# A change to a kernel

A Trainium2 kernel in raw Bass. Each change is traced through the code before it is run; then its result is given, and at the end why.

## The inputs

From the reference program:

~~~python
D_MODEL = 2048
BATCH = 1
SEQ = 256
DEPTH = 1
CHUNK = 64
Q_BLOCK = 128
FOX_HEADS = 8
FOX_HEAD_DIM = 128
FOX_WIDTH = FOX_HEADS * FOX_HEAD_DIM
HG_HEADS = 8
HG_KEY_DIM = 128
HG_VAL_DIM = 128
HG_KW = HG_HEADS * HG_KEY_DIM
HG_VW = HG_HEADS * HG_VAL_DIM
PEER_HEADS = 8
PEER_NKEYS = 128
PEER_EXPERTS = PEER_NKEYS * PEER_NKEYS
PEER_DKEY = 256
PEER_HALF = PEER_DKEY // 2
PEER_TOPK = 16
PEER_TOK_BLOCK = 128
EPS = 1e-6
SPLIT_SIZES = (FOX_WIDTH, FOX_WIDTH, FOX_WIDTH, FOX_HEADS,
               HG_KW, HG_KW, HG_VW, HG_VW,
               D_MODEL, D_MODEL)
N_IN = sum(SPLIT_SIZES)
kernel_name = "fox_hgrn2_peer_gated_hybrid"
_drawn_inputs = setup_inputs
def setup_inputs(seed: int = 0) -> dict:
    key = jax.random.key(seed)
    ks = jax.random.split(key, 16)
    f32 = jnp.float32
    nrm = lambda k, shape, s: (jax.random.normal(k, shape, f32) * s)
    return {
        "x": nrm(ks[0], (BATCH, SEQ, D_MODEL), 1.0),
        "norm1_g": 1.0 + nrm(ks[1], (DEPTH, D_MODEL), 0.02),
        "w_in": nrm(ks[2], (DEPTH, D_MODEL, N_IN), D_MODEL ** -0.5),
        "fox_f_bias": 2.0 + nrm(ks[3], (DEPTH, FOX_HEADS), 0.1),
        "hg_lb_logits": nrm(ks[4], (DEPTH + 1, HG_KW), 0.1),
        "hg_norm_g": 1.0 + nrm(ks[5], (DEPTH, HG_VW), 0.02),
        "w_a_up": nrm(ks[6], (DEPTH, FOX_WIDTH, D_MODEL), FOX_WIDTH ** -0.5),
        "w_b_up": nrm(ks[7], (DEPTH, HG_VW, D_MODEL), HG_VW ** -0.5),
        "w_o": nrm(ks[8], (DEPTH, D_MODEL, D_MODEL), D_MODEL ** -0.5),
        "norm2_g": 1.0 + nrm(ks[9], (DEPTH, D_MODEL), 0.02),
        "peer_wq": nrm(ks[10], (DEPTH, D_MODEL, PEER_HEADS * PEER_DKEY), D_MODEL ** -0.5),
        "peer_keys": nrm(ks[11], (DEPTH, PEER_HEADS, 2, PEER_NKEYS, PEER_HALF), PEER_HALF ** -0.5),
        "peer_u": nrm(ks[12], (DEPTH, PEER_EXPERTS, D_MODEL), D_MODEL ** -0.5),
        "peer_v": nrm(ks[13], (DEPTH, PEER_EXPERTS, D_MODEL), (PEER_HEADS * PEER_TOPK) ** -0.5),
        "norm_f_g": 1.0 + nrm(ks[14], (D_MODEL,), 0.02),
    }
def setup_inputs(seed=0):
    import zlib
    import numpy as np
    out = dict(_drawn_inputs(seed))
    spreads = {}
    factors = {'norm1_g': 4.518,
     'fox_f_bias': 3.882,
     'hg_lb_logits': 8.0,
     'hg_norm_g': 21.357,
     'norm2_g': 64.0,
     'norm_f_g': 7.763}
    for name, (base, spread) in spreads.items():
        noise = np.random.default_rng([zlib.crc32(name.encode()), seed]).standard_normal(out[name].shape)
        drawn = base * np.exp(spread * noise) if base else spread * noise
        out[name] = __import__('jax').numpy.asarray(drawn.astype(out[name].dtype))
    for name, factor in factors.items():
        out[name] = (out[name] * factor).astype(out[name].dtype)
    return out
~~~

## The kernel

This version passes the check below. Parts that the changes do not touch are left out, as marked.

~~~python
import numpy as np
import concourse.bass as bass
from concourse import mybir
from contextlib import ExitStack
P = 128
S = 256
NT = S // P
D = 2048
KD = D // P
H = 8
HW = H * P
GW = 512
FB = GW // P
CH = 64
EPS = 1e-6
TOPK = 16
NSEL = H * TOPK
SCALE = float(P) ** -0.5
COL_FQ, COL_FV, COL_FF = 0, 2 * HW, 3 * HW
COL_HQ = COL_FF + H
COL_HI = COL_HQ + 2 * HW
COL_GA = COL_HI + 2 * HW
COL_GB = COL_GA + D
G_HQF, G_HIG, G_FQK, G_FV, G_GA, G_AUP, G_GB, G_WO, G_WQ, G_END = 0, 4, 8, 12, 14, 18, 22, 30, 34, 38
UK = 4
def units_of(g):
    narrow = G_AUP <= g < G_GB or (G_GB <= g < G_WO and (g - G_GB) % 2)
    return (HW if narrow else D) // P // UK
UNIT0 = [sum(units_of(i) for i in range(g)) for g in range(G_END + 1)]
LEVELS = 8
MASKED = LEVELS - 1
SLOTS = 8
GATHERS = NT * NSEL
FOUR = 4
FIRST_FROM = 72
GROUPS = GATHERS // FOUR
ROW_AT = (24, 152, 32, 40, 48, 56, 64, 72, 80, 88)
LAST_TEN = 124
SC = 4
CW = 704
DW = D - CW
VHALF = (slice(0, 768), slice(768, DW))
YHALF = (slice(CW, CW + DW // 2), slice(CW + DW // 2, D))
VPIECES = (((0, 512), (512, 768)), ((768, 1024), (1024, DW)))
VBANKS = ((0, 512), (512, 1024), (1024, DW))
BLOCKS = P
BATCHES = P // SC
CRING = 5
WIDE_FROM = 14 * CRING
RAWS = 3
WHOLE_FROM = 32
PIECES = 4
SPREAD_FROM, SPREAD_TWICE = 35, 57
IJ_GROUP = 45
PAIR_FIRST = 4
GATE_AT = (GROUPS // 2 - 4, GROUPS - 6)
ACT_WEIGHTS = SPREAD_TWICE - SPREAD_FROM
AHEAD_FROM = 47
PLACES = 16
RING = 8
NEG = -1.0e30
TANH_A, TANH_B = 0.7978845608028654, 0.044715
# ... lines 63 to 68 left out
    for pair in range(4):
# ... lines 70 to 76 left out
USES = scratch_uses()
def half_of(name):
    return dict(USES)[name]
def use_number(name):
    half, count = half_of(name), 0
    for other, h in USES:
        count += h == half
        if other == name:
            return count
def on_pool(q):
    return q % FOUR == FOUR - 1 and FOUR <= q < GATHERS - 1
def buffer_of(q):
    if q < FOUR:
        return q
    if q < LAST_TEN:
        return (q - FOUR) % len(ROW_AT)
    return 2 + (q - LAST_TEN) % SLOTS
def uses_before(q, j):
    return sum(buffer_of(p) == j for p in range(q))
def spread(g):
    twice = 2 * max(0, g - SPREAD_TWICE)
    first = max(0, min(g, SPREAD_TWICE) - SPREAD_FROM) + twice
    return range(min(BATCHES, first), min(BATCHES, first + (g >= SPREAD_FROM) + (g >= SPREAD_TWICE)))
def parts(g):
    if g <= PAIR_FIRST:
        return range(2 * max(0, g - 1), 2 * g)
    later = g - PAIR_FIRST - 1
    first = 2 * PAIR_FIRST + later + (later + 3) // 4
    return range(min(56, first), min(56, first + 1 + (later % 4 == 0)))
def maker(n):
    return "act" if n < 12 or n % RING == 3 and n >= PLACES else "pool"
def place(n):
    return n if n < PLACES else n % RING
def last_in_place(n):
    return n - PLACES if n < PLACES + RING else n - RING
def start_at(s):
    return s % CRING if s < WIDE_FROM else (s - WIDE_FROM) % (2 * CRING)
def weights_at(n):
    pair = (n + 1) // 2
    if n < WHOLE_FROM:
        return [(pair, 0), (pair, 1)] if n % 2 else []
    return [(pair, 1 - n % 2)] if WHOLE_FROM < n and pair < BLOCKS // 2 else []
def starts_before(s):
    return [p for p in range(s) if start_at(p) == start_at(s)]
def halves(a, size):
    blocks = a.rearrange("p (n u h) -> p n u h", u=2, h=size // 2)
    return blocks[:, :, 0, :], blocks[:, :, 1, :]
class Chain:
    def __init__(self, engine, sem):
        self.engine, self.sem, self.n, self.turn = engine, sem, 0, 0
    def link(self, instruction):
        self.n += 1
        instruction.then_inc(self.sem, 1)
        self.engine.wait_ge(self.sem, self.n + self.turn)
    def enter(self, i, links):
        self.turn, self.start, self.links = i * links, self.n, links
    def leave(self, turns):
        assert self.n - self.start == self.links, (self.n - self.start, self.links)
        self.n, self.turn = self.start + self.links * turns, 0
def build(nc, x, norm1_g, w_in, fox_f_bias, hg_lb_logits, hg_norm_g, w_a_up, w_b_up, w_o, norm2_g,
          peer_wq, peer_keys, peer_u, v_gather, v_dense, norm_f_g, out):
    fp32, u32, f32r = mybir.dt.float32, mybir.dt.uint32, mybir.dt.float32r
    ALU, ACT, AX = mybir.AluOpType, mybir.ActivationFunctionType, mybir.AxisListType
    ds = bass.ds
    x_d = x.rearrange("b (t p) d -> p (b t) d", p=P)
    out_d = out.rearrange("b (t p) d -> p (b t) d", p=P)
# ... lines 143 to 150 left out
    with ctx:
        def sb(name, shape, dt=fp32):
            return ctx.enter_context(nc.sbuf_tensor(name, shape, dt))
        def sem(name):
            return ctx.enter_context(nc.semaphore(name))
        ident = sb("ident", [P, P])
# ... lines 157 to 164 left out
        stat = sb("stat", [P, 6, 16])
# ... lines 166 to 168 left out
        KB = 256
        arena_at = (nc.sbuf_base + 31) // 32 * 32
        sb("arena", [P, 202 * KB])
        def at(name, kib, shape, dt=fp32):
            return nc.alloc_sbuf_tensor_at(name, [P, *shape], dt, offset=arena_at + int(kib * 1024))
        X = at("X", 0, [NT, D])
# ... lines 175 to 195 left out
        weight_of1 = at("weight_of1", 32, [P, P])
        weight_of = [[at(f"weight_of0_{q}", kib, [P // PIECES, P]) for q, kib in enumerate((16, 128, 144, 168))],
                     [weight_of1[:, q * P // PIECES:(q + 1) * P // PIECES, :] for q in range(PIECES)]]
        v_raw = [at(f"v_raw{n}", kib, [DW]) for n, kib in enumerate((112, 117.25, 105))]
        v_hi = at("v_hi", 184, [2, DW], f32r)
        v_lo = [at(f"v_lo{n}", kib, [DW], f32r) for n, kib in enumerate((160, 40))]
        e_hi, e_lo = at("e_hi", 97, [2, NT, 2 * P], f32r), at("e_lo", 101, [2, NT, 2 * P], f32r)
        gain_f = at("gain_f", 16, [D])
        y_first = at("y_first", 128, [NT, CW])
        starts = [at(f"starts{n}", kib, [CW]) for n, kib in enumerate(
            (122.5, 125.25, 194.5, 197.25, 165.25, 24, 26.75, 29.5, 32.25, 35))]
        ff_room = at("ff_room", 200, [2 * KB])
        room = [0]
        def carve(name, *shape, dt=fp32):
            lo, room[0] = room[0], room[0] + int(np.prod(shape)) * 4
            assert room[0] <= 16 * 1024
            return nc.alloc_sbuf_tensor_at(name, [P, *shape], dt, offset=arena_at + 96 * 1024 + lo)
# ... lines 213 to 219 left out
        def spare(name, *shape, dt=fp32):
            lo, spot[0] = spot[0], spot[0] + int(np.prod(shape)) * 4
            assert spot[0] <= 12 * 1024
            return nc.alloc_sbuf_tensor_at(name, [P, *shape], dt, offset=arena_at + 184 * 1024 + lo)
# ... lines 224 to 253 left out
        acc = ctx.enter_context(nc.psum_tensor("acc", [P, 2, 2 * GW], fp32))
        scr = ctx.enter_context(nc.psum_tensor("scr", [P, 2, 2 * GW], fp32))
        vbank = scr[:, 1, 0:GW]
        scatter_bank = [half[:, n, SC * P:2 * SC * P] for half in (scr, acc) for n in range(2)]
        iota_ps, iota16_ps = vbank[:, 0:P], vbank[:, P:P + TOPK]
        topf_ps = vbank[:, 144:208].rearrange("p (h c k) -> p h c k", h=2, c=2)
        top_second = vbank[:, 208:240].rearrange("p (h k) -> p h k", h=2)
# ... lines 261 to 271 left out
        squared, mean_ready, root_ready, normed = sem("squared"), sem("mean_ready"), sem("root_ready"), sem("normed")
# ... lines 273 to 294 left out
        row_used = [sem(f"row_used{j}") for j in range(len(ROW_AT))]
# ... lines 296 to 298 left out
        a_one, a_dist, a_ready, b_hot_ready, hot_used, scattered = (
            sem("a_one"), sem("a_dist"), [sem("a_ready0"), sem("a_ready1_pool"), sem("a_ready1_act")], sem("b_hot_ready"), sem("hot_used"), sem("scattered"))
        start_landed = [sem(f"start_landed{j}") for j in range(2 * CRING)]
        x_added = sem("x_added")
        v_landed = [sem(f"v_landed{j}") for j in range(RAWS)]
        e_hi_ready, e_ready, v_hi_ready, v_ready, v_used = (
            sem("e_hi_ready"), sem("e_ready"), sem("v_hi_ready"), sem("v_ready"), sem("v_used"))
        first_gained, first_out = sem("first_gained"), sem("first_out")
        y_summed, y_ready, out_done = sem("y_summed"), sem("y_ready"), sem("out_done")
        block = ctx.enter_context(nc.Block())
        @block.sync
        def _(sp):
            sp.dma_start(vec[:, :], hg_lb_logits.rearrange("l (h p) -> (l h) p", p=P)).then_inc(vec_in, 16)
            for t in (1, 0):
                sp.dma_start(X[:, t, :], x_d[:, t, :]).then_inc(x_in[t], 16)
            sp.dma_start(gain1, norm1_g.partition_broadcast(P).rearrange("q l f -> q (l f)")).then_inc(gain1_in, 16)
            def load(src, cols, m, u, wait=True):
                if wait:
                    sp.wait_ge(lo_ready, u - 1)
                    sp.sem_inc(granted_w, 1)
                sp.dma_start(raw[:, m % 2, :, :], src[:, m * UK:(m + 1) * UK, cols]).then_inc(raw_landed[m % 2], 16)
            def load_loop(g0, groups, src, col0):
                n = units_of(g0)
                with sp.Fori(0, groups) as i:
                    for m in range(n):
                        load(src, ds(col0 + i * GW, GW), m, UNIT0[g0] + m + i * n)
            for m in range(4):
                load(w_in_d, slice(COL_HQ, COL_HQ + GW), m, m, wait=m >= 2)
            sp.dma_start(wff[:, :, :], w_in_d[:, :, COL_FF:COL_FF + H]).then_inc(small_in, 16)
            sp.dma_start(ff_bias[:, :], fox_f_bias.rearrange("l h -> h l")).then_inc(small_in, 16)
            load_loop(G_HQF + 1, 3, w_in_d, COL_HQ + GW)
            load_loop(G_HIG, 4, w_in_d, COL_HI)
            load_loop(G_FQK, 4, w_in_d, COL_FQ)
            load_loop(G_FV, 2, w_in_d, COL_FV)
            load_loop(G_GA, 4, w_in_d, COL_GA)
            load_loop(G_AUP, 4, w_a_d, 0)
            with sp.Fori(0, 4) as i:
                for m in range(units_of(G_GB)):
                    load(w_in_d, ds(COL_GB + i * GW, GW), m, UNIT0[G_GB] + m + 6 * i)
                for m in range(units_of(G_GB + 1)):
                    load(w_b_d, ds(i * GW, GW), m, UNIT0[G_GB + 1] + m + 6 * i)
            load_loop(G_WO, 4, w_o_d, 0)
            load_loop(G_WQ, 4, wq_d, 0)
            def load_v(n):
                sp.dma_start(v_raw[n % RAWS][:, :], v_dense[:, n, :]).then_inc(v_landed[n % RAWS], 16)
            sp.wait_ge(hot_used, 2 + BATCHES + 11)
            load_v(0)
            sp.wait_ge(hot_used, 2 + BATCHES + 14)
            load_v(1)
            sp.wait_ge(scattered, 2 + NT * P // SC)
            load_v(2)
            for n in range(RAWS, BLOCKS):
                sp.wait_ge(v_ready, 2 * (n - RAWS) + 2)
                sp.sem_inc(granted_w, 1)
                load_v(n)
            for t in range(NT):
                sp.wait_ge(first_out, t + 1)
                sp.dma_start(out_d[:, t, 0:CW], y_first[:, t, :]).then_inc(out_done, 16)
                for n, cols in enumerate(YHALF):
                    sp.wait_ge(y_ready, 2 * t + n + 1)
                    sp.dma_start(out_d[:, t, cols], X[:, t, cols]).then_inc(out_done, 16)
            sp.wait_ge(out_done, 16 * 3 * NT)
        @block.gpsimd
        def _(pool):
# ... lines 363 to 426 left out
            def product(q):
                j = buffer_of(q)
                pool.wait_ge(row_landed[j], 16 * (uses_before(q, j) + 1))
                g.tensor_tensor(slots[j][:, :], slots[j][:, :], N1[:, q // NSEL, :], ALU.mult).then_inc(product_ready, 1)
            pool.wait_ge(h2_ready, NT)
# ... lines 432 to 437 left out
            for n in range(BATCHES):
                if maker(n) == "pool":
                    if n >= PLACES:
                        pool.wait_ge(hot_used, 2 + BATCHES + last_in_place(n) + 1)
                        pool.sem_inc(granted, 1)
                    elif n == 12:
                        pool.wait_ge(product_ready, sum(map(on_pool, range(GATHERS))))
                    for c in range(SC):
                        last = g.tensor_scalar(hot_a1[place(n)][:, c, :], iota_p, ijT[:, 1, 0, n * SC + c:n * SC + c + 1],
# ... lines 447 to 449 left out
            for s in range(NT * NSEL):
                if s == NSEL:
                    pool.wait_ge(v_used, 2 * P // PIECES)
                    pool.dma_start(gain_f[:, :], norm_f_g.rearrange("(l f) -> l f", l=1).partition_broadcast(P)
                                   .rearrange("q l f -> q (l f)")).then_inc(gain_f_in, 16)
                if s == CRING - 1:
                    pool.wait_ge(scattered, 2 + NT * P // SC)
                j, used = start_at(s), starts_before(s)
                if s == WIDE_FROM + CRING:
                    pool.wait_ge(e_ready, WHOLE_FROM)
                if used:
                    pool.wait_ge(x_added, used[-1] + 1)
                pool.sem_inc(granted, 1)
                pool.indirect_dma_start(starts[j][:, :], None, v_gather[:, :],
# ... lines 464 to 466 left out
        def _(act):
            a = nc.scalar
            def hi(g, m, i=0, per=0):
                u = UNIT0[g] + m
                act.wait_ge(raw_landed[m % 2], (u // 2 + 1) * 16 + i * per * 8)
                if u >= 2 or per:
                    act.wait_ge(unit_done, u - 1 + i * per)
                a.activation(w_hi[:, m % 2, :, :], raw[:, m % 2, :, :], ACT.Copy).then_inc(hi_ready, 1)
            def group(g):
                for m in range(units_of(g)):
                    hi(g, m)
            act.wait_ge(x_in[1], 16)
            a.activation(N1[:, 1, :], X[:, 1, :], ACT.Square, accum_out=stat[:, 0, 1:2]).then_inc(squared, 1)
            act.wait_ge(mean_ready, 1)
            a.activation(stat[:, 2, 0:NT], stat[:, 1, 0:NT], ACT.Sqrt).then_inc(root_ready, 1)
            hi(0, 0)
            def split_hi(name, to, ready):
                half = half_of(name)
                act.wait_ge(scr_ready[half], use_number(name))
                a.activation(to, scr[:, half, :].rearrange("p (k s) -> p k s", k=to.shape[1]),
                             ACT.Copy).then_inc(ready, 1)
            split_hi("h0", hT_hi[:, 0:4, :], h_hi_ready)
            hi(0, 1)
# ... lines 490 to 515 left out
            def decay(lv):
                act.wait_ge(diff_ready, lv + 1)
                a.activation(level[lv % 2], level[lv % 2], ACT.Exp).then_inc(decay_ready, 1)
# ... lines 519 to 550 left out
            def gate_a(n):
                act.wait_ge(unit_done, UNIT0[G_GA + n + 1])
                a.activation(T1[:, n * 2 * GW:(n + 1) * 2 * GW], acc[:, n % 2, :], ACT.Sigmoid).then_inc(ga_ready, 1)
                act.wait_ge(ga_ready, n + 1)
                act.sem_inc(acc_free[n % 2], 1)
# ... lines 556 to 563 left out
            def hi_ya(n):
                act.wait_ge(ya_in, n + 1)
                a.activation(ya_hi[:, 4 * n:4 * n + 4, :], yaT[:, 4 * n:4 * n + 4, :], ACT.Copy).then_inc(ya_hi_ready, 1)
# ... lines 567 to 591 left out
            def hi_merged(n):
                split_hi(f"merged{n}", hT_hi[:, 4 * n:4 * n + 4, :], merged_hi)
# ... lines 594 to 641 left out
            def sum_product(q):
                act.wait_ge(product_ready, sum(map(on_pool, range(q + 1))))
                row = slots[buffer_of(q)][:, :]
                a.activation(row, row, ACT.Copy, accum_out=hid_sum[:, q // NSEL, q % NSEL:q % NSEL + 1]
                             ).then_inc(row_used[buffer_of(q)], 1)
            def gate_curve(t):
                act.wait_ge(shifted, t + 1)
                a.activation(gate[:, :], gate[:, :], ACT.Exp).then_inc(gate_exp, 1)
            def hid_curve(t):
                act.wait_ge(tanh_in, t + 1)
                a.activation(curve, curve, ACT.Tanh).then_inc(tanh_ready, 1)
            def scatter_out(t, n):
                act.wait_ge(hot_used, 2 + t * BATCHES + n + 1)
                src = scatter_bank[n % 4 if t else n % 2].rearrange("p (s a) -> p s a", a=P)
                tokens = slice(n * SC, (n + 1) * SC)
                if t:
                    a.activation(weight_of1[:, :, tokens].rearrange("p a s -> p s a"), src, ACT.Copy
                                 ).then_inc(scattered, 1)
                    return
                for q in range(PIECES):
                    w = P // PIECES
                    to = weight_of[t][q][:, :, tokens].rearrange("p a s -> p s a")
                    last = a.activation(to, src[:, :, q * w:(q + 1) * w], ACT.Copy)
                last.then_inc(scattered, 1)
            def hot_first(t, n):
                if t == 0:
                    act.wait_ge(hot_used, 1 + n)
                elif n >= PLACES:
                    act.wait_ge(hot_used, 2 + BATCHES + last_in_place(n) + 1)
                elif n == RING:
                    act.wait_ge(h_used, 1)
                to = hot_a1[place(n)][:, :, :] if t else hot_a[:, n % 2, :, :]
                for c in range(SC):
                    last = a.activation(to[:, c, :], iota_p, ACT.Abs, scale=-1.0,
                                        bias=ijT[:, t, 0, n * SC + c:n * SC + c + 1])
                last.then_inc(a_dist, 1)
                made[0] += 1
                act.wait_ge(a_dist, made[0])
                last = a.activation(to, to, ACT.Relu, scale=-1.0, bias=1.0)
                if t == 0 and n < ACT_WEIGHTS:
                    last.then_inc(a_one, 1)
                    act.wait_ge(a_one, n + 1)
                    for c in range(SC):
                        last = a.activation(to[:, c, :], to[:, c, :], ACT.Copy,
                                            scale=gateT[:, 0, n * SC + c:n * SC + c + 1])
                last.then_inc(a_ready[2 if t else 0], 1)
# ... lines 688 to 710 left out
            for n in range(BATCHES):
                if n + 6 < BATCHES and n + 6 >= PLACES and maker(n + 6) == "act":
                    hot_first(1, n + 6)
                scatter_out(1, n)
            act.wait_ge(scattered, 2 + NT * P // SC)
            def high_e(pair, t):
                if pair >= 2:
                    act.wait_ge(v_used, 4 * pair - 4)
                q, at0 = 2 * pair // (P // PIECES), 2 * pair % (P // PIECES)
                a.activation(e_hi[:, pair % 2, t, :],
                             weight_of[t][q][:, at0:at0 + 2, :].rearrange("p a s -> p (a s)"), ACT.Copy
                             ).then_inc(e_hi_ready, 1)
            def square_first(t):
                act.wait_ge(x_added, (t + 1) * NSEL)
                a.activation(y_first[:, t, :], X[:, t, 0:CW], ACT.Square, accum_out=stat[:, 5, t:t + 1]
                             ).then_inc(squared, 1)
            high_e(0, 0)
            high_e(0, 1)
            for n in range(BLOCKS):
                act.wait_ge(v_landed[n % RAWS], 16 * (n // RAWS + 1))
                if n >= 2:
                    act.wait_ge(v_used, 2 * (n - 2) + 2)
                a.activation(v_hi[:, n % 2, :], v_raw[n % RAWS][:, :], ACT.Copy).then_inc(v_hi_ready, 1)
                for pair, t in weights_at(n):
                    high_e(pair, t)
                if n == FIRST_FROM:
                    square_first(0)
            square_first(1)
            act.wait_ge(squared, 1 + 4 * NT + NT)
            a.activation(stat[:, 5, 8:8 + NT], stat[:, 5, 0:NT], ACT.Sqrt)
            junk = weight_of[1][0][:, :, :].rearrange("p a s -> p (a s)")[:, 0:DW]
            for t in range(NT):
                act.wait_ge(y_summed, t + 1)
                a.activation(junk, X[:, t, CW:D], ACT.Square, accum_out=stat[:, 5, NT + t:NT + t + 1]
                             ).then_inc(squared, 1)
                act.wait_ge(squared, 1 + 5 * NT + t + 1)
            act.wait_ge(mean_ready, 4)
            a.activation(stat[:, 2, 0:NT], stat[:, 1, 0:NT], ACT.Sqrt).then_inc(root_ready, 1)
            for t in range(NT):
                act.wait_ge(first_gained, t + 1)
# ... lines 751 to 754 left out
        def _(dve):
# ... lines 756 to 762 left out
            def lo(g, m):
                dve.wait_ge(hi_ready, UNIT0[g] + m + 1)
                v.tensor_tensor(w_lo[:, m % 2, :, :], raw[:, m % 2, :, :], w_hi[:, m % 2, :, :].bitcast(fp32),
                                ALU.subtract).then_inc(lo_ready, 1)
            def scratch(name):
                dve.wait_ge(scr_ready[half_of(name)], use_number(name))
                return half_of(name)
            def inverse_root(n, width, count):
                m, root, r, s = (stat[:, k, 0:n] for k in (1, 2, 3, 4))
                v.tensor_scalar(m, stat[:, 0, 0:n], 1.0 / width, EPS, ALU.mult, ALU.add).then_inc(mean_ready, 1)
                dve.wait_ge(root_ready, count)
                link(v.reciprocal(r, root))
                link(v.tensor_tensor(s, r, r, ALU.mult))
                link(v.tensor_tensor(s, s, m, ALU.mult))
                link(v.tensor_scalar(s, s, -0.5, 1.5, ALU.mult, ALU.add))
                link(v.tensor_tensor(r, r, s, ALU.mult))
# ... lines 779 to 797 left out
            def scale_x(part):
                cols = slice(part * D // 2, (part + 1) * D // 2)
                for t in range(NT):
                    v.scalar_tensor_tensor(out=N1[:, t, cols], in0=X[:, t, cols], scalar=stat[:, 3, t:t + 1],
                                           in1=gain1[:, cols], op0=ALU.mult, op1=ALU.mult).then_inc(normed, 1)
# ... lines 803 to 821 left out
            def copy_group(g, to):
                dve.wait_ge(unit_done, UNIT0[g + 1])
                src = acc[:, g % 2, :]
                if len(to.shape) == 3:
                    src = src.rearrange("p (t n) -> p t n", t=NT)
                v.tensor_copy(to, src).then_inc(acc_free[g % 2], 1)
            def copied(g):
                dve.wait_ge(acc_free[g % 2], g // 2 + 2)
                dve.wait_ge(acc_free[1 - g % 2], (g + 1) // 2 + 1)
            def hqf(n):
                copy_group(G_HQF + n, Z1[:, n * 2 * GW:(n + 1) * 2 * GW])
            def hig(n):
                copy_group(G_HIG + n, N1[:, :, n * GW:(n + 1) * GW])
            def fqk(n):
                copy_group(G_FQK + n, Z2[:, n * 2 * GW:(n + 1) * 2 * GW])
# ... lines 837 to 884 left out
            def times(lv):
                dve.wait_ge(decay_ready, lv + 1)
                size = 2 << lv
                (e_lo, e_up), (k_lo, _), (_, q_up) = (halves(b, size) for b in (level[lv % 2], k_hg, q_hg))
                v.tensor_tensor(e_lo, e_lo, k_lo, ALU.mult)
                v.tensor_tensor(e_up, e_up, q_up, ALU.mult).then_inc(level_ready, 1)
# ... lines 891 to 959 left out
            def copy_o(t):
                half = scratch(f"o{t}")
                v.tensor_copy(o_hg[:, t, :], scr[:, half, :]).then_inc(o_ready, 1)
                dve.wait_ge(o_ready, 2 - t)
                dve.sem_inc(scr_free[half], 1)
# ... lines 965 to 991 left out
            def copy_pT(pair):
                half = scratch(f"pT{pair}")
                v.tensor_copy(probT, scr[:, half, :].rearrange("p (b s) -> p b s", b=2)[:, :, 0:384]
                              ).then_inc(pT_ready, 1)
                dve.wait_ge(pT_ready, pair + 1)
                dve.sem_inc(scr_free[half], 1)
# ... lines 998 to 1005 left out
            def lo_ya(n):
                dve.wait_ge(ya_hi_ready, n + 1)
                k = slice(4 * n, 4 * n + 4)
                v.tensor_tensor(ya_lo[:, k, :], yaT[:, k, :], ya_hi[:, k, :].bitcast(fp32),
                                ALU.subtract).then_inc(ya_split, 1)
# ... lines 1011 to 1036 left out
            def times_ya(n):
                dve.wait_ge(unit_done, UNIT0[G_AUP + n + 1])
                dve.wait_ge(ga_ready, n + 1)
                part = T1[:, n * 2 * GW:(n + 1) * 2 * GW]
                v.tensor_tensor(part, part, acc[:, n % 2, :], ALU.mult).then_inc(acc_free[n % 2], 1)
# ... lines 1042 to 1147 left out
            def top_keys(t, u):
                top16(topv[:, u, :], scores[t][:, u, :], topi[:, u, :])
# ... lines 1150 to 1196 left out
            def later_part(n):
                pairs = n // 8 + 1
                select_part(pairs // 4, pairs % 4, n % 8)
            def copy_q(n):
                copy_group(G_WQ + n, T2[:, D + n % 2 * 2 * GW:D + (n % 2 + 1) * 2 * GW])
                copied(G_WQ + n)
                dve.sem_inc(q_copied, 1)
# ... lines 1204 to 1255 left out
            def hot_second(t, n):
                dve.wait_ge(hot_used, max(2 + BATCHES, BATCHES + n) if t else 1 + n)
                to = hot_b1[n % 3] if t else hot_b[:, n % 2, :, :]
                if t == 0 and n < ACT_WEIGHTS:
                    v.tensor_tensor(to, iota_ps.unsqueeze(1).to_broadcast([P, SC, P]),
                                    ijT[:, 0, 1, n * SC:(n + 1) * SC].unsqueeze(2).to_broadcast([P, SC, P]),
                                    ALU.is_equal).then_inc(b_hot_ready, 1)
                    return
                for c in range(SC):
                    token = slice(n * SC + c, n * SC + c + 1)
                    last = v.tensor_scalar(to[:, c, :], iota_p if t else iota_ps, ijT[:, t, 1, token], gateT[:, t, token],
                                           ALU.is_equal, ALU.mult)
                last.then_inc(b_hot_ready, 1)
# ... lines 1269 to 1295 left out
            def copy_ij(t):
                dve.wait_ge(ij_landed, t + 1)
                v.tensor_copy(ijT[:, t, :, :], scr[:, 0, 0:2 * P].rearrange("p (c s) -> p c s", c=2)
                              ).then_inc(ij_ready, 1)
                dve.wait_ge(ij_ready, t + 1)
            def copy_gate(t):
                dve.wait_ge(gate_landed, t + 1)
                v.tensor_copy(gateT[:, t, :], scr[:, 0, 0:P]).then_inc(gateT_ready, 1)
                dve.wait_ge(gateT_ready, t + 1)
# ... lines 1305 to 1331 left out
            copy_gate(1)
            for n in range(BATCHES):
                hot_second(1, n)
            def low_e(pair, t):
                dve.wait_ge(e_hi_ready, 2 * pair + t + 1)
                q, at0 = 2 * pair // (P // PIECES), 2 * pair % (P // PIECES)
                v.tensor_tensor(e_lo[:, pair % 2, t, :],
                                weight_of[t][q][:, at0:at0 + 2, :].rearrange("p a s -> p (a s)"),
                                e_hi[:, pair % 2, t, :].bitcast(fp32), ALU.subtract).then_inc(e_ready, 1)
            def add_start(s):
                t, k = s // NSEL, s % NSEL
                dve.wait_ge(start_landed[start_at(s)], 16 * (len(starts_before(s)) + 1))
                if s:
                    dve.wait_ge(x_added, s)
                v.scalar_tensor_tensor(out=X[:, t, 0:CW], in0=starts[start_at(s)][:, :], scalar=weight[:, t, k:k + 1],
                                       in1=X[:, t, 0:CW], op0=ALU.mult, op1=ALU.add).then_inc(x_added, 1)
            def gain_first(t):
                if t == 0:
                    dve.wait_ge(gain_f_in, 16)
                dve.wait_ge(squared, 1 + 4 * NT + t + 1)
                v.tensor_tensor(y_first[:, t, :], X[:, t, 0:CW], gain_f[:, 0:CW], ALU.mult
                                ).then_inc(first_gained, 1)
            low_e(0, 0)
            low_e(0, 1)
            for n in range(BLOCKS):
                dve.wait_ge(v_hi_ready, n + 1)
                if n < WHOLE_FROM:
                    for c, cols in enumerate(VHALF):
                        if n:
                            dve.wait_ge(v_used, 2 * (n - 1) + c + 1)
                        v.tensor_tensor(v_lo[0][:, cols], v_raw[n % RAWS][:, cols], v_hi[:, n % 2, cols].bitcast(fp32),
                                        ALU.subtract).then_inc(v_ready, 1)
                        add_start(2 * n + c)
                    for pair, t in weights_at(n):
                        low_e(pair, t)
                else:
                    if n == WHOLE_FROM:
                        dve.wait_ge(v_used, 2 * n)
                    elif n > WHOLE_FROM + 1:
                        dve.wait_ge(v_used, 2 * (n - 2) + 2)
                    v.tensor_tensor(v_lo[n % 2][:, :], v_raw[n % RAWS][:, :], v_hi[:, n % 2, :].bitcast(fp32),
                                    ALU.subtract).then_inc(v_ready, 2)
                    add_start(2 * n)
                    for pair, t in weights_at(n):
                        low_e(pair, t)
                    add_start(2 * n + 1)
                if n == FIRST_FROM + 2:
                    gain_first(0)
            dve.wait_ge(x_added, NT * NSEL)
            gain_first(1)
            y = [acc[:, :, :].rearrange("p a n -> p (a n)"), scr[:, :, :].rearrange("p a n -> p (a n)")]
            for t in range(NT):
                dve.wait_ge(v_used, 2 * BLOCKS - 1 + t)
                v.tensor_tensor(X[:, t, CW:D], y[t][:, 0:DW], X[:, t, CW:D], ALU.add).then_inc(y_summed, 1)
            dve.wait_ge(squared, 1 + 5 * NT + NT)
            link(v.tensor_tensor(stat[:, 0, 0:NT], stat[:, 5, 0:NT], stat[:, 5, NT:2 * NT], ALU.add))
            inverse_root(NT, D, 4)
            dve.sem_inc(r_ready, 1)
            for t in range(NT):
                for cols in YHALF:
                    v.scalar_tensor_tensor(out=X[:, t, cols], in0=X[:, t, cols], scalar=stat[:, 3, t:t + 1],
                                           in1=gain_f[:, cols], op0=ALU.mult, op1=ALU.mult).then_inc(y_ready, 1)
        @block.tensor
        def _(pe):
            t_ = nc.tensor
            def enter(name):
                if use_number(name) > 1:
                    pe.wait_ge(scr_free[half_of(name)], use_number(name) - 1)
                return half_of(name)
            def done(name, last):
                last.then_inc(scr_ready[half_of(name)], 1)
# ... lines 1403 to 1474 left out
            def own(u):
                return u * P, u * P
# ... lines 1477 to 1640 left out
            def turn_ij(t):
                if t:
                    pe.wait_ge(gateT_ready, t)
                pe.wait_ge(expert_ready, 4 * t + 4)
                for c in range(2):
                    last = t_.transpose(scr[:, 0, c * P:(c + 1) * P], ij[:, t, c, :], ident[:, :])
                last.then_inc(ij_landed, 1)
            def turn_gate(t):
                pe.wait_ge(ij_ready, t + 1)
                pe.wait_ge(weight_ready, t + 1)
                t_.transpose(scr[:, 0, 0:P], weight[:, t, :], ident[:, :]).then_inc(gate_landed, 1)
            def scatter(t, n):
                pe.wait_ge(scattered, max(2 + BATCHES, BATCHES + n - 1) if t else 1 + n)
                if t == 0:
                    pe.wait_ge(a_ready[0], n + 1)
                else:
                    by = maker(n)
                    pe.wait_ge(a_ready[("pool", "act").index(by) + 1], sum(maker(m) == by for m in range(n + 1)))
                pe.wait_ge(b_hot_ready, t * BATCHES + 1 + n)
                for c in range(SC):
                    last = t_.matmul(scatter_bank[n % 4 if t else n % 2][:, c * P:(c + 1) * P],
                                     hot_b1[n % 3][:, c, :] if t else hot_b[:, n % 2, c, :],
                                     hot_a1[place(n)][:, c, :] if t else hot_a[:, n % 2, c, :],
                                     start=True, stop=True)
                last.then_inc(hot_used, 1)
            pe.wait_ge(scr_free[0], use_number("score2"))
            pe.wait_ge(scr_free[1], use_number("score3"))
# ... lines 1668 to 1670 left out
                if n == spread(IJ_GROUP)[0]:
                    turn_ij(1)
                scatter(0, n)
            turn_gate(1)
            for n in range(BATCHES):
                scatter(1, n)
            pe.wait_ge(scattered, 2 + NT * P // SC)
            for n in range(BLOCKS):
                e_cols = slice(n % 2 * P, (n % 2 + 1) * P)
                def add(t, pieces, low):
                    pe.wait_ge(e_ready, n // 2 * 2 + t + 1)
                    flat = (acc, scr)[t][:, :, :].rearrange("p a n -> p (a n)")
                    eh, el = e_hi[:, n // 2 % 2, t, e_cols], e_lo[:, n // 2 % 2, t, e_cols]
                    for at0, end in pieces:
                        to, cols = flat[:, at0:end], slice(at0, end)
                        clear, stop = n == 0 and at0 % GW == 0, n == BLOCKS - 1
                        t_.matmul(to, eh, v_hi[:, n % 2, cols], start=clear, stop=False, skip_group_check=True)
                        t_.matmul(to, eh, low[:, cols], start=False, stop=False, skip_group_check=True)
                        last = t_.matmul(to, el, v_hi[:, n % 2, cols], start=False, stop=stop, skip_group_check=True)
                    return last
                if n < WHOLE_FROM:
                    for c in range(2):
                        pe.wait_ge(v_ready, 2 * n + c + 1)
                        for t in range(NT):
                            last = add(t, VPIECES[c], v_lo[0])
                        last.then_inc(v_used, 1)
                else:
                    pe.wait_ge(v_ready, 2 * n + 2)
                    for t in range(NT):
                        add(t, VBANKS, v_lo[n % 2]).then_inc(v_used, 1)
_INS = ["x", "norm1_g", "w_in", "fox_f_bias", "hg_lb_logits", "hg_norm_g", "w_a_up", "w_b_up", "w_o", "norm2_g",
        "peer_wq", "peer_keys", "peer_u", "v_gather", "v_dense", "norm_f_g"]
def kernel(**inputs):
    import numpy as np
    import concourse.bacc as bacc
    from concourse.bass_utils import run_bass_kernel_spmd as run
    nc = bacc.Bacc("TRN2", target_bir_lowering=False, num_devices=1)
    laid = dict(inputs)
    peer_v = np.asarray(laid.pop("peer_v"))[0]
    laid["v_gather"] = peer_v[:, 0:CW]
    laid["v_dense"] = peer_v[:, CW:D].reshape(P, P, DW).transpose(1, 0, 2)
    arrays, args = {}, []
    for name in _INS:
        a = np.ascontiguousarray(laid[name])
        arrays[f"in_{name}"] = a
        args.append(nc.dram_tensor(f"in_{name}", a.shape, mybir.dt.from_np(a.dtype), kind="ExternalInput").ap())
    args.append(nc.dram_tensor("out_0", (1, S, D), mybir.dt.float32, kind="ExternalOutput").ap())
    build(nc, *args)
    return run(nc, [arrays], core_ids=[0]).results[0]["out_0"]
~~~

## The check

Each version is built for the chip and then run in the instruction-level simulator with its race detector on. The run must end, and the outputs must be finite and agree with the reference within bounds. A version can fail by a data race, a semaphore race, a deadlock, NaN or inf, wrong values, a read of memory that it has not written, or a refusal by the build. The simulator fills memory that was never written with NaN and refuses most reads of bytes that still belong to an earlier tile. The race detector takes semaphore waits and drains, with what follows from them, as order. Queue order serves between TensorE's matmuls and transposes, except in the row-tile case below; on another engine it does not order a compute instruction's write after an earlier compute instruction's read, whatever the distance. It also counts as data races, when nothing orders them, two engines on one PSUM bank and 32-partition quadrant, reads included; two matmuls from different row tiles of one tiling mode into one bank and quadrant; and two Pool instructions in which different Q7 cores both read or both write the same 16 partitions, the cores being counted from each operand's start partition. A wait on an engine's compute instruction covers its earlier compute instructions. Most reads of SBUF or PSUM bytes last written under another tensor's name are refused, padding included.

## Change 1, to the kernel above

~~~diff
--- before.py
+++ after.py
@@ -39,16 +39,14 @@
 SC = 4
 CW = 704
 DW = D - CW
-VHALF = (slice(0, 768), slice(768, DW))
 YHALF = (slice(CW, CW + DW // 2), slice(CW + DW // 2, D))
-VPIECES = (((0, 512), (512, 768)), ((768, 1024), (1024, DW)))
 VBANKS = ((0, 512), (512, 1024), (1024, DW))
 BLOCKS = P
 BATCHES = P // SC
-CRING = 5
-WIDE_FROM = 14 * CRING
+CRING = 7
+STARTS_AHEAD = 4
+WIDE_FROM = 10 * CRING
 RAWS = 3
-WHOLE_FROM = 32
 PIECES = 4
 SPREAD_FROM, SPREAD_TWICE = 35, 57
 IJ_GROUP = 45
@@ -113,9 +111,7 @@
     return s % CRING if s < WIDE_FROM else (s - WIDE_FROM) % (2 * CRING)
 def weights_at(n):
     pair = (n + 1) // 2
-    if n < WHOLE_FROM:
-        return [(pair, 0), (pair, 1)] if n % 2 else []
-    return [(pair, 1 - n % 2)] if WHOLE_FROM < n and pair < BLOCKS // 2 else []
+    return [(pair, 1 - n % 2)] if 0 < n and pair < BLOCKS // 2 else []
 def starts_before(s):
     return [p for p in range(s) if start_at(p) == start_at(s)]
 def halves(a, size):
@@ -196,14 +192,15 @@
         weight_of1 = at("weight_of1", 32, [P, P])
         weight_of = [[at(f"weight_of0_{q}", kib, [P // PIECES, P]) for q, kib in enumerate((16, 128, 144, 168))],
                      [weight_of1[:, q * P // PIECES:(q + 1) * P // PIECES, :] for q in range(PIECES)]]
-        v_raw = [at(f"v_raw{n}", kib, [DW]) for n, kib in enumerate((112, 117.25, 105))]
+        v_raw = [at(f"v_raw{n}", kib, [DW]) for n, kib in enumerate((112, 117.25, 2.75))]
         v_hi = at("v_hi", 184, [2, DW], f32r)
-        v_lo = [at(f"v_lo{n}", kib, [DW], f32r) for n, kib in enumerate((160, 40))]
+        v_lo = [at(f"v_lo{n}", kib, [DW], f32r) for n, kib in enumerate((160, 10.75))]
         e_hi, e_lo = at("e_hi", 97, [2, NT, 2 * P], f32r), at("e_lo", 101, [2, NT, 2 * P], f32r)
         gain_f = at("gain_f", 16, [D])
         y_first = at("y_first", 128, [NT, CW])
+        y_dense = at("y_dense", 133.5, [NT, DW])
         starts = [at(f"starts{n}", kib, [CW]) for n, kib in enumerate(
-            (122.5, 125.25, 194.5, 197.25, 165.25, 24, 26.75, 29.5, 32.25, 35))]
+            (122.5, 125.25, 194.5, 197.25, 165.25, 105, 107.75, 24, 26.75, 29.5, 32.25, 35, 37.75, 40.5))]
         ff_room = at("ff_room", 200, [2 * KB])
         room = [0]
         def carve(name, *shape, dt=fp32):
@@ -254,7 +251,7 @@
         acc = ctx.enter_context(nc.psum_tensor("acc", [P, 2, 2 * GW], fp32))
         scr = ctx.enter_context(nc.psum_tensor("scr", [P, 2, 2 * GW], fp32))
         vbank = scr[:, 1, 0:GW]
-        scatter_bank = [half[:, n, SC * P:2 * SC * P] for half in (scr, acc) for n in range(2)]
+        scatter_bank = [scr[:, 0, GW:2 * GW], scr[:, 1, GW:2 * GW], vbank, acc[:, 1, GW:2 * GW]]
         iota_ps, iota16_ps = vbank[:, 0:P], vbank[:, P:P + TOPK]
         topf_ps = vbank[:, 144:208].rearrange("p (h c k) -> p h c k", h=2, c=2)
         top_second = vbank[:, 208:240].rearrange("p (h k) -> p h k", h=2)
@@ -299,12 +296,12 @@
         a_one, a_dist, a_ready, b_hot_ready, hot_used, scattered = (
             sem("a_one"), sem("a_dist"), [sem("a_ready0"), sem("a_ready1_pool"), sem("a_ready1_act")], sem("b_hot_ready"), sem("hot_used"), sem("scattered"))
         start_landed = [sem(f"start_landed{j}") for j in range(2 * CRING)]
-        x_added = sem("x_added")
+        x_added, x_summed = sem("x_added"), sem("x_summed")
         v_landed = [sem(f"v_landed{j}") for j in range(RAWS)]
         e_hi_ready, e_ready, v_hi_ready, v_ready, v_used = (
             sem("e_hi_ready"), sem("e_ready"), sem("v_hi_ready"), sem("v_ready"), sem("v_used"))
         first_gained, first_out = sem("first_gained"), sem("first_out")
-        y_summed, y_ready, out_done = sem("y_summed"), sem("y_ready"), sem("out_done")
+        y_gained, y_ready, out_done = sem("y_gained"), sem("y_ready"), sem("out_done")
         block = ctx.enter_context(nc.Block())
         @block.sync
         def _(sp):
@@ -341,22 +338,23 @@
             load_loop(G_WQ, 4, wq_d, 0)
             def load_v(n):
                 sp.dma_start(v_raw[n % RAWS][:, :], v_dense[:, n, :]).then_inc(v_landed[n % RAWS], 16)
+            sp.wait_ge(x_summed, 1)
+            load_v(2)
             sp.wait_ge(hot_used, 2 + BATCHES + 11)
             load_v(0)
             sp.wait_ge(hot_used, 2 + BATCHES + 14)
             load_v(1)
-            sp.wait_ge(scattered, 2 + NT * P // SC)
-            load_v(2)
             for n in range(RAWS, BLOCKS):
                 sp.wait_ge(v_ready, 2 * (n - RAWS) + 2)
                 sp.sem_inc(granted_w, 1)
                 load_v(n)
             for t in range(NT):
+                for n in range(2):
+                    cols = slice(n * DW // 2, (n + 1) * DW // 2)
+                    sp.wait_ge(y_ready, 2 * t + n + 1)
+                    sp.dma_start(out_d[:, t, YHALF[n]], y_dense[:, t, cols]).then_inc(out_done, 16)
                 sp.wait_ge(first_out, t + 1)
                 sp.dma_start(out_d[:, t, 0:CW], y_first[:, t, :]).then_inc(out_done, 16)
-                for n, cols in enumerate(YHALF):
-                    sp.wait_ge(y_ready, 2 * t + n + 1)
-                    sp.dma_start(out_d[:, t, cols], X[:, t, cols]).then_inc(out_done, 16)
             sp.wait_ge(out_done, 16 * 3 * NT)
         @block.gpsimd
         def _(pool):
@@ -452,11 +450,11 @@
                     pool.wait_ge(v_used, 2 * P // PIECES)
                     pool.dma_start(gain_f[:, :], norm_f_g.rearrange("(l f) -> l f", l=1).partition_broadcast(P)
                                    .rearrange("q l f -> q (l f)")).then_inc(gain_f_in, 16)
-                if s == CRING - 1:
+                if s == STARTS_AHEAD:
                     pool.wait_ge(scattered, 2 + NT * P // SC)
                 j, used = start_at(s), starts_before(s)
                 if s == WIDE_FROM + CRING:
-                    pool.wait_ge(e_ready, WHOLE_FROM)
+                    pool.wait_ge(e_ready, P // PIECES)
                 if used:
                     pool.wait_ge(x_added, used[-1] + 1)
                 pool.sem_inc(granted, 1)
@@ -711,7 +709,15 @@
             for n in range(BATCHES):
                 if n + 6 < BATCHES and n + 6 >= PLACES and maker(n + 6) == "act":
                     hot_first(1, n + 6)
-                scatter_out(1, n)
+                if n < BATCHES - 1:
+                    scatter_out(1, n)
+            def high_v(n):
+                act.wait_ge(v_landed[n % RAWS], 16 * (n // RAWS + 1))
+                if n >= 2:
+                    act.wait_ge(v_used, 2 * (n - 2) + 2)
+                a.activation(v_hi[:, n % 2, :], v_raw[n % RAWS][:, :], ACT.Copy).then_inc(v_hi_ready, 1)
+            act.wait_ge(hot_used, 2 + 2 * BATCHES)
+            high_v(0)
             act.wait_ge(scattered, 2 + NT * P // SC)
             def high_e(pair, t):
                 if pair >= 2:
@@ -727,21 +733,20 @@
             high_e(0, 0)
             high_e(0, 1)
             for n in range(BLOCKS):
-                act.wait_ge(v_landed[n % RAWS], 16 * (n // RAWS + 1))
-                if n >= 2:
-                    act.wait_ge(v_used, 2 * (n - 2) + 2)
-                a.activation(v_hi[:, n % 2, :], v_raw[n % RAWS][:, :], ACT.Copy).then_inc(v_hi_ready, 1)
+                if n:
+                    high_v(n)
                 for pair, t in weights_at(n):
                     high_e(pair, t)
                 if n == FIRST_FROM:
                     square_first(0)
+            act.wait_ge(squared, 1 + 4 * NT + 1)
+            a.activation(stat[:, 5, 8:9], stat[:, 5, 0:1], ACT.Sqrt)
             square_first(1)
-            act.wait_ge(squared, 1 + 4 * NT + NT)
-            a.activation(stat[:, 5, 8:8 + NT], stat[:, 5, 0:NT], ACT.Sqrt)
+            y = [acc[:, :, :].rearrange("p a n -> p (a n)"), scr[:, :, :].rearrange("p a n -> p (a n)")]
             junk = weight_of[1][0][:, :, :].rearrange("p a s -> p (a s)")[:, 0:DW]
             for t in range(NT):
-                act.wait_ge(y_summed, t + 1)
-                a.activation(junk, X[:, t, CW:D], ACT.Square, accum_out=stat[:, 5, NT + t:NT + t + 1]
+                act.wait_ge(v_used, 2 * BLOCKS - 1 + t)
+                a.activation(junk, y[t][:, 0:DW], ACT.Square, accum_out=stat[:, 5, NT + t:NT + t + 1]
                              ).then_inc(squared, 1)
                 act.wait_ge(squared, 1 + 5 * NT + t + 1)
             act.wait_ge(mean_ready, 4)
@@ -1332,6 +1337,9 @@
             copy_gate(1)
             for n in range(BATCHES):
                 hot_second(1, n)
+            dve.wait_ge(hot_used, 2 + 2 * BATCHES)
+            v.tensor_copy(weight_of1[:, :, P - SC:P].rearrange("p a s -> p s a"),
+                          scatter_bank[(BATCHES - 1) % 4].rearrange("p (s a) -> p s a", a=P)).then_inc(scattered, 1)
             def low_e(pair, t):
                 dve.wait_ge(e_hi_ready, 2 * pair + t + 1)
                 q, at0 = 2 * pair // (P // PIECES), 2 * pair % (P // PIECES)
@@ -1351,46 +1359,40 @@
                 dve.wait_ge(squared, 1 + 4 * NT + t + 1)
                 v.tensor_tensor(y_first[:, t, :], X[:, t, 0:CW], gain_f[:, 0:CW], ALU.mult
                                 ).then_inc(first_gained, 1)
-            low_e(0, 0)
-            low_e(0, 1)
             for n in range(BLOCKS):
                 dve.wait_ge(v_hi_ready, n + 1)
-                if n < WHOLE_FROM:
-                    for c, cols in enumerate(VHALF):
-                        if n:
-                            dve.wait_ge(v_used, 2 * (n - 1) + c + 1)
-                        v.tensor_tensor(v_lo[0][:, cols], v_raw[n % RAWS][:, cols], v_hi[:, n % 2, cols].bitcast(fp32),
-                                        ALU.subtract).then_inc(v_ready, 1)
-                        add_start(2 * n + c)
-                    for pair, t in weights_at(n):
-                        low_e(pair, t)
-                else:
-                    if n == WHOLE_FROM:
-                        dve.wait_ge(v_used, 2 * n)
-                    elif n > WHOLE_FROM + 1:
-                        dve.wait_ge(v_used, 2 * (n - 2) + 2)
-                    v.tensor_tensor(v_lo[n % 2][:, :], v_raw[n % RAWS][:, :], v_hi[:, n % 2, :].bitcast(fp32),
-                                    ALU.subtract).then_inc(v_ready, 2)
-                    add_start(2 * n)
-                    for pair, t in weights_at(n):
-                        low_e(pair, t)
-                    add_start(2 * n + 1)
+                if n >= 2:
+                    dve.wait_ge(v_used, 2 * (n - 2) + 2)
+                elif n == 1:
+                    dve.wait_ge(x_summed, NT)
+                v.tensor_tensor(v_lo[n % 2][:, :], v_raw[n % RAWS][:, :], v_hi[:, n % 2, :].bitcast(fp32),
+                                ALU.subtract).then_inc(v_ready, 2)
+                if n == 0:
+                    low_e(0, 0)
+                    low_e(0, 1)
+                add_start(2 * n)
+                for pair, t in weights_at(n):
+                    low_e(pair, t)
+                add_start(2 * n + 1)
                 if n == FIRST_FROM + 2:
                     gain_first(0)
             dve.wait_ge(x_added, NT * NSEL)
+            def gain_dense(t):
+                dve.wait_ge(v_used, 2 * BLOCKS - 1 + t)
+                y = (acc, scr)[t][:, :, :].rearrange("p a n -> p (a n)")
+                v.tensor_tensor(y_dense[:, t, :], y[:, 0:DW], gain_f[:, CW:D], ALU.mult).then_inc(y_gained, 1)
+            gain_dense(0)
             gain_first(1)
-            y = [acc[:, :, :].rearrange("p a n -> p (a n)"), scr[:, :, :].rearrange("p a n -> p (a n)")]
-            for t in range(NT):
-                dve.wait_ge(v_used, 2 * BLOCKS - 1 + t)
-                v.tensor_tensor(X[:, t, CW:D], y[t][:, 0:DW], X[:, t, CW:D], ALU.add).then_inc(y_summed, 1)
+            gain_dense(1)
             dve.wait_ge(squared, 1 + 5 * NT + NT)
             link(v.tensor_tensor(stat[:, 0, 0:NT], stat[:, 5, 0:NT], stat[:, 5, NT:2 * NT], ALU.add))
             inverse_root(NT, D, 4)
             dve.sem_inc(r_ready, 1)
+            dve.wait_ge(y_gained, NT)
             for t in range(NT):
-                for cols in YHALF:
-                    v.scalar_tensor_tensor(out=X[:, t, cols], in0=X[:, t, cols], scalar=stat[:, 3, t:t + 1],
-                                           in1=gain_f[:, cols], op0=ALU.mult, op1=ALU.mult).then_inc(y_ready, 1)
+                for n in range(2):
+                    part = y_dense[:, t, n * DW // 2:(n + 1) * DW // 2]
+                    v.tensor_scalar(part, part, stat[:, 3, t:t + 1], None, ALU.mult).then_inc(y_ready, 1)
         @block.tensor
         def _(pe):
             t_ = nc.tensor
@@ -1671,10 +1673,22 @@
                 if n == spread(IJ_GROUP)[0]:
                     turn_ij(1)
                 scatter(0, n)
+            def take_residual(t, *pieces):
+                flat = (acc, scr)[t][:, :, :].rearrange("p a n -> p (a n)")
+                for at0, end in pieces:
+                    last = t_.matmul(flat[:, at0:end], ident[:, :], X[:, t, CW + at0:CW + end], start=True, stop=False,
+                                     skip_group_check=True)
+                return last
+            last_row = buffer_of(GATHERS - 1)
+            pe.wait_ge(row_used[last_row], uses_before(GATHERS, last_row))
+            take_residual(0, VBANKS[0], VBANKS[2])
             turn_gate(1)
+            take_residual(0, VBANKS[1]).then_inc(x_summed, 1)
             for n in range(BATCHES):
                 scatter(1, n)
+            take_residual(1, VBANKS[0])
             pe.wait_ge(scattered, 2 + NT * P // SC)
+            take_residual(1, VBANKS[1], VBANKS[2]).then_inc(x_summed, 1)
             for n in range(BLOCKS):
                 e_cols = slice(n % 2 * P, (n % 2 + 1) * P)
                 def add(t, pieces, low):
@@ -1683,21 +1697,14 @@
                     eh, el = e_hi[:, n // 2 % 2, t, e_cols], e_lo[:, n // 2 % 2, t, e_cols]
                     for at0, end in pieces:
                         to, cols = flat[:, at0:end], slice(at0, end)
-                        clear, stop = n == 0 and at0 % GW == 0, n == BLOCKS - 1
-                        t_.matmul(to, eh, v_hi[:, n % 2, cols], start=clear, stop=False, skip_group_check=True)
+                        stop = n == BLOCKS - 1
+                        t_.matmul(to, eh, v_hi[:, n % 2, cols], start=False, stop=False, skip_group_check=True)
                         t_.matmul(to, eh, low[:, cols], start=False, stop=False, skip_group_check=True)
                         last = t_.matmul(to, el, v_hi[:, n % 2, cols], start=False, stop=stop, skip_group_check=True)
                     return last
-                if n < WHOLE_FROM:
-                    for c in range(2):
-                        pe.wait_ge(v_ready, 2 * n + c + 1)
-                        for t in range(NT):
-                            last = add(t, VPIECES[c], v_lo[0])
-                        last.then_inc(v_used, 1)
-                else:
-                    pe.wait_ge(v_ready, 2 * n + 2)
-                    for t in range(NT):
-                        add(t, VBANKS, v_lo[n % 2]).then_inc(v_used, 1)
+                pe.wait_ge(v_ready, 2 * n + 2)
+                for t in range(NT):
+                    add(t, VBANKS, v_lo[n % 2]).then_inc(v_used, 1)
 _INS = ["x", "norm1_g", "w_in", "fox_f_bias", "hg_lb_logits", "hg_norm_g", "w_a_up", "w_b_up", "w_o", "norm2_g",
         "peer_wq", "peer_keys", "peer_u", "v_gather", "v_dense", "norm_f_g"]
 def kernel(**inputs):
~~~

### Trace

**1. Hunks.**
- Constants: `VHALF`, `VPIECES`, `WHOLE_FROM` go; `CRING` 7, `STARTS_AHEAD` 4, `WIDE_FROM` 70.
- `weights_at`: one (pair, t) for each n > 0.
- `v_raw2` moves to 2.75 KiB and `v_lo1` to 10.75 KiB, both inside `X`.
- New `y_dense` at 133.5 KiB; `starts` has 14 slots.
- `scatter_bank`: entry 2 becomes `vbank`.
- Semaphores: `x_summed` is new; `y_gained` replaces `y_summed`.
- SP: `load_v(2)` comes first, behind `x_summed`; the output is read from `y_dense`.
- Pool: the `scattered` wait is at s = 4; the `e_ready` wait is 32.
- ACT: the last `scatter_out` goes; `high_v(0)` comes early; a Sqrt moves; Square reads PSUM `y[t]`.
- DVE: copies the last scatter bank; one loop form; `gain_dense` reads PSUM; scaling on `y_dense`.
- PE: `take_residual` seeds `acc` and `scr` with identity matmuls; loop matmuls have `start=False`.

**2. Banks.** Each partition row of `acc` and `scr` is 2048 fp32, four banks of 512. `flat[:, 0:1344]` (DW = 1344) covers banks 0, 1 and 2 of each tensor. The scatter banks are now scr bank 1, scr bank 3, scr bank 2 (`vbank`) and acc bank 3. No scatter touches acc banks 0 to 2, so the t = 0 seed survives `scatter(1, n)`. `take_residual(1, VBANKS[0])` writes scr bank 0, last read by `copy_gate(1)`. That copy ends with `dve.wait_ge(gateT_ready, t + 1)` before `hot_second(1, n)`, whose `b_hot_ready` PE waits on in `scatter`. Scr banks 1 and 2 are seeded after `pe.wait_ge(scattered, 66)`.

**3. Written bits.** Each seed has `start=True` on its own bank. The Trainium skill, "PSUM — Partial Sum Buffer", states that such a matmul clears the bits of its bank only and sets those of the columns it writes. Later `start=False` matmuls therefore add. All scatter matmuls precede the scr bank 1 and 2 seeds in PE order. The sums hold residual plus product.

**4. Aliases in X.** `X[:, 0, CW:D]` is bytes 2816 to 8192; `v_raw2` starts at 2.75 KiB = 2816 and is 5376 bytes, ending at 8192. `X[:, 1, CW:D]` starts at 8192 + 2816 = 11008 = 10.75 KiB, which is `v_lo1`. Is the old content read first? `sp.wait_ge(x_summed, 1)` follows all three t = 0 seeds, since matmuls complete in order. `dve.wait_ge(x_summed, NT)` precedes the first write of `v_lo[1]` at n = 1. Afterwards the printed code reads only `X[:, t, 0:CW]`. Earlier users of `X` and of acc banks 0 to 2 (`add_residual`, `square_x`, `dot`) are left out.

**5. `scattered` with two incrementers.** ACT increments it for n = 0..30, up to 65, and DVE adds one after `hot_used >= 66`. Can DVE's increment meet a lower wait? `scatter(1, 31)` waits for `max(34, 62)` = 62, so DVE's increment comes after 62 is reached. No printed wait lies at 63 to 65; the next is 66, which needs all increments. The DVE copy reads acc bank 3 after `hot_used >= 66`; ACT's read of that bank at n = 27 is the increment to 62, which `scatter(1, 31)` waited for.

**6. `starts` and `y_dense`.** Slots 5 and 6 (105 to 110.5 KiB) take the old `v_raw2` room, first written at s = 5 and 6, after the `scattered` wait at s = 4. Slots 7 to 13 span 24 to 43.25 KiB, inside `weight_of0_0` (16 to 32) and the first piece of `weight_of1` (32 to 48). They are first used at s = 77, behind `e_ready >= 32`: `low_e` runs (0,0), (0,1), then n = 1 gives (1,0), n = 2 gives (1,1), so 32 increments cover pairs 0 to 15, the whole piece q = 0. `y_dense` spans 133.5 to 144 KiB, after `y_first` (128 to 133.5), inside `weight_of0_1`, last read at pair 31. It is written at the end, by `gain_dense`, before any read.

**7. Loop counts.** PE at n waits `e_ready >= n // 2 * 2 + t + 1`. At n = 2, t = 1 that is 4, given by DVE at n = 2 after `v_ready` reaches 6; ACT's `high_e(1, 1)` has no wait. At n = 3, `high_e(2, 0)` waits `v_used >= 4`, the end of PE n = 1. At n = 126, (63, 1) brings `e_ready` to 128, which n = 126 and 127 need. SP loads block 2 behind `x_summed >= 1`, which PE gives before the scatters. No cycle appears.

**8. The tail, ACT against DVE on PSUM.** ACT runs
`act.wait_ge(v_used, 2 * BLOCKS - 1 + t)` and then `a.activation(junk, y[t][:, 0:DW], ACT.Square, ...)`.
DVE runs
`dve.wait_ge(v_used, 2 * BLOCKS - 1 + t)` and then `v.tensor_tensor(y_dense[:, t, :], y[:, 0:DW], gain_f[:, CW:D], ALU.mult)`.
For t = 0 both wait for 255 and both read acc banks 0 to 2 on all 128 partitions. Does anything order them?
- ACT before DVE: before `gain_dense(0)` the highest count of `squared` DVE has waited for is in `gain_first(0)`, at 1 + 8 + 1 = 10, the increment of `square_first(0)`. The PSUM square of t = 0 is increment 12. DVE waits for 13 only after `gain_dense(1)`.
- DVE before ACT: ACT waits `x_added >= 256` in `square_first(1)`, the last `add_start`, which precedes `gain_dense(0)`. `y_gained` is waited on only by DVE.

The removed `act.wait_ge(y_summed, t + 1)` was the order between the two engines, and ACT then read SBUF. The Trainium skill, "PSUM — Partial Sum Buffer", reports that a ScalarE read with a VectorE read on one bank and quadrant raises `PSUM_COLLISION`, and the check counts such reads as a data race. The two reads of `acc` are unordered.

For t = 1 both wait for 256. `gain_first(1)` waits `squared >= 11`, which is `square_first(1)`, not the square of `scr` at 13. The reads of scr banks 0 to 2 are unordered as well.

**9. Remaining places.**
- `scatter(1, 2)` writes `vbank`, where `iota_ps` is read by `hot_second(0, n)` on DVE; `b_hot_ready >= 35` covers those. Other users (`select_part` among them) are left out.
- `high_v(0)` writes `v_hi` at 184 KiB over the `spare` tensors after `hot_used >= 66`, the last scatter matmul. Which tensors lie there is left out.
- The moved Sqrt reads `stat[:, 5, 0:1]` after `squared >= 10`, its writer.
- `junk` lies in `weight_of1` at 32 KiB over `starts` slots, written after `x_added >= 256`.
- `gain_dense` has one PSUM input, and `gain_f_in` was waited on in `gain_first(0)`.
- `dve.wait_ge(y_gained, NT)` orders the in-place scaling of `y_dense`.

**10. Weighing.** Steps 2 to 7 close on printed waits, apart from users of acc, `X` and `vbank` in lines left out; a fault there would also be a data race or a refused read. Step 8 is missing an order on every schedule: ACT's Square and DVE's `gain_dense(0)` read the same acc banks with no semaphore between them, and the same holds for scr at t = 1. The version is expected to build, run to the tail and be stopped there by the race detector with a PSUM bank conflict.

Verdict before the run: it fails with a data race (chance of passing: 5 in 100).

### Result

The version failed with a data race.

~~~text
PsumBankConflict: PSUM bank conflict (core 0): Activation READ(acc) and the earlier DVE READ(acc) both use PSUM bank 0, partitions 0-31, and nothing orders them: the earlier instruction is DVE instruction #1644 and engine Activation is only synchronized with DVE instructions through #1643.
Prior Instruction I-9655 : DVE TensorTensor wait:S[v_used]>=255 out=[dt.float32@y_dense_96_set:[[2688, 128], [1, 1344]]] in=[dt.float32@acc_set:[[2048, 128], [1, 1344]], dt.float32@gain_f_94_set+704:[[2048, 128], [1, 1344]]] op=AluOpType.mult  update:S[y_gained]++1
Current Instruction I-5837 : ACT Activation wait:S[v_used]>=255 out=[dt.float32@weight_of1_81_set:[[16384, 128], [1, 1344]], dt.float32@stat_set+82:[[96, 128], [1, 1]]] in=[dt.float32@acc_set:[[2048, 128], [1, 1344]], 0, 1, 0] func=ActivationFunctionType.Square  update:S[squared]++1
~~~

## Trying a fix

Step 8 found this fault: the message's DVE TensorTensor #1644 is `gain_dense(0)`, the Activation is the t = 0 Square. Both wait only for `v_used` 255 and read `acc` bank 0. `y_gained`, incremented after each DVE read, restores the missing order for both t.

~~~diff
--- before.py
+++ after.py
@@ -746,5 +746,5 @@
             junk = weight_of[1][0][:, :, :].rearrange("p a s -> p (a s)")[:, 0:DW]
             for t in range(NT):
-                act.wait_ge(v_used, 2 * BLOCKS - 1 + t)
+                act.wait_ge(y_gained, t + 1)
                 a.activation(junk, y[t][:, 0:DW], ACT.Square, accum_out=stat[:, 5, NT + t:NT + t + 1]
                              ).then_inc(squared, 1)
~~~

Each Square now follows the DVE read of the same banks, and through its `v_used` wait the matmuls too. No cycle arises: before `gain_dense(1)` DVE needs only `squared` 11, which `square_first(1)` gives before the ACT waits. The increments of `y_gained` come in DVE order, so the wait for 1 is safe. The remaining risk is a later tail conflict or a wrong value that the stop hid, perhaps in left-out lines. Chance of passing: 88 in 100.

The patched version passed the check.

The run confirms that waiting for `y_gained` closes the race for both t, and no later fault shows; it was not run on a chip. The patch cures the fault and keeps the rest of the change: the Square of each t still reads PSUM, now after `gain_dense` of the same t. "DVE needs only `squared` 11" is incomplete: `gain_dense(1)` also waits for `v_used` 256, which PE gives without this ACT wait, so no cycle follows.

## Why change 1 failed

The rule: two engines on one PSUM bank and 32-partition quadrant need an order, reads included. The check states it, and the Trainium skill, "PSUM — Partial Sum Buffer", agrees: such pairs, when they overlap in time, raise `PSUM_COLLISION` and mostly return wrong data, so on a chip the failing version would likely be wrong too (inferred, not run). Before the change ACT squared `X` in SBUF behind `y_summed`, so in the tail only DVE read these banks.

The trace in hindsight. Step 8 decided it, and its counts 10, 12, 13 and 255 hold on recount. One detail of step 1 is false: `weights_at` does not give a pair "for each n > 0", because at n = 127 the pair is 64 and the list is empty. Nothing in the trace rests on it, and step 7 rightly ends the pairs at n = 126. The second conflict of step 8, on `scr` at t = 1, was not reported by the failing run; the same patched wait orders it. Steps 4, 5 and 9 rested partly on left-out lines: earlier users of `X`, acc and `vbank`, further waits on `scattered`, the tensors under `v_hi`. The patched version leaves those places unchanged and passes, which settles these doubts for the simulator only.

To carry over. When a change moves a read from an SBUF copy to the PSUM accumulator itself, list every engine that reads or writes those banks in the same 32-partition quadrant, and find an order between each pair of accesses from two engines, by a semaphore wait or a drain or what follows from them. A shared wait on the producing matmul orders both readers after TensorE, not against each other.
